# A change to a kernel

A Trainium2 kernel in Tile. Each change is traced through the code before it is run; then its result is given, and at the end why.

## The inputs

From the reference program:

~~~python
D_MODEL = 2048
BATCH = 1
SEQ = 512
DEPTH = 1
N_META = 16
CONV_K = 4
GDN_HEADS = 8
GDN_DK = 128
GDN_DV = 128
GDN_CHUNK = 64
GLA_HEADS = 4
GLA_DK = 128
GLA_DV = 256
GLA_CHUNK = 16
GLA_GATE_RANK = 16
GLA_GATE_NORMALIZER = 16.0
GDN_QK = GDN_HEADS * GDN_DK
GDN_V = GDN_HEADS * GDN_DV
GLA_QK = GLA_HEADS * GLA_DK
GLA_V = GLA_HEADS * GLA_DV
MIX_WIDTH = GDN_V + GLA_V
D_FF = -(-8 * D_MODEL // (3 * 256)) * 256
IN_SPLITS = (2 * GDN_QK + GDN_V, GDN_V, GDN_HEADS, GDN_HEADS, GLA_QK, GLA_QK, GLA_V, GLA_V, GLA_GATE_RANK)
D_IN = sum(IN_SPLITS)
IN_OFFSETS = tuple(int(i) for i in np.cumsum(IN_SPLITS)[:-1])
NORM_EPS = 1e-6
kernel_name = "hybrid_gdn_gla_meta_block"
_first_inputs = setup_inputs
_narrow_inputs = setup_inputs
~~~

The reference program's inputs, by name, type and shape:

~~~text
x: float32 [1, 512, 2048]
meta_tokens: float32 [16, 2048]
attn_norm_w: float32 [1, 2048]
w_in: float32 [1, 2048, 7200]
gdn_conv_w: float32 [1, 4, 3072]
gdn_a_log: float32 [1, 8]
gdn_dt_bias: float32 [1, 8]
gdn_norm_w: float32 [1, 128]
gla_gate_w2: float32 [1, 16, 512]
gla_gate_b: float32 [1, 512]
gla_norm_w: float32 [1, 256]
w_out: float32 [1, 2048, 2048]
ffn_norm_w: float32 [1, 2048]
w_gate: float32 [1, 2048, 5632]
w_up: float32 [1, 2048, 5632]
w_down: float32 [1, 5632, 2048]
final_norm_w: float32 [2048]
~~~

## The kernel

This version passes the check below. Parts that the changes do not touch are left out, as marked.

~~~python
import math
from contextlib import ExitStack
import concourse.bass as bass
import concourse.tile as tile
from concourse import mybir
from concourse.masks import make_identity
from concourse._compat import with_exitstack
F32 = mybir.dt.float32
F32R = mybir.dt.float32r
I32 = mybir.dt.int32
AF = mybir.ActivationFunctionType
ALU = mybir.AluOpType
AX = mybir.AxisListType.X
PSUM = bass.MemoryType.PSUM
DRAM = bass.MemoryType.DRAM
P = 128
D = 2048
KT = D // P
NM = 16
T = 512
NT = T // P
L = NM + T
HL = L // 2
DFF = 5632
EPS = 1e-6
GH, DK = 8, 128
LH = 4
O_Q, O_K, O_V, O_Z, O_A = 0, 1024, 2048, 3072, 4096
O_LQ, O_LK, O_LV, O_LR, O_LO = 4112, 4624, 5136, 6160, 7184
NCH = 5
AR = 21
TB = 11
RAW = 2
WB = 3
DMA_NS = (500, 3500)
SEM_NS = 200
WARM = 9
ORDER = "q0 k0 a0 v0 q1 k1 v1 q2 k2 v2 q3 k3 v3 Q0 V0 V1 Q1 V2 V3 z0 z1 z2 z3 R0 R1 R2 R3"
ZC = 1
EAGER = 1
LATE = 3
SPARE = 2
LIM = 6500
SP_CONV = 2
SP_GLA = 2
SQ = 1
# ... lines 47 to 52 stand in the diff
    now = 0.0
    last = None
    dma = 0.0
    chain = 0.0
class Paced:
    def __init__(self, eng, clock, fixed, rate):
        self.eng, self.clock, self.fixed, self.rate = eng, clock, fixed, rate
        self.end = 0.0
    def __getattr__(self, name):
        f, ck = getattr(self.eng, name), self.clock
        def issue(*args, **kw):
            out = kw.get("out", args[0] if args else None)
            if name == "dma_start":
                ck.dma = max(ck.dma + DMA_NS[0], ck.chain + DMA_NS[1])
            elif self.rate is None:
                n = math.prod(out.shape[1:])
                cost = n / 2.4 * (1 if kw.get("rhs", out).dtype == F32R else 4) + 4
                ck.now += cost
                ck.chain = max(ck.chain, ck.now) + SEM_NS
            elif hasattr(out, "shape"):
                hop = SEM_NS - 60 if ck.last is not self else 0
                ck.last = self
                self.end = max(self.end, ck.now, ck.chain + hop) + self.fixed + math.prod(out.shape[1:]) / self.rate
# ... lines 76 to 79 left out
def tile_block(
    ctx: ExitStack, tc: tile.TileContext,
    x, meta, attn_w, w_in, conv_w, a_log, dt_bias, gdn_w, w2, gate_b, gla_w,
    w_out, ffn_w, w_gate, w_up, w_down, final_w, out,
):
    nc = tc.nc
    clock = Clock()
    V, A, G, PE, SP = (Paced(*a) for a in (
        (nc.vector, clock, 80, 0.96), (nc.scalar, clock, 170, 1.4), (nc.gpsimd, clock, 200, 0.8),
        (nc.tensor, clock, 0, None), (nc.sync, clock, 0, 1.0)))
    mm = PE.matmul
    LN_EXP = "natural_log_exp_and_others"
    def pool(stack, name, **kw):
        return stack.enter_context(tc.tile_pool(name=name, bufs=kw.pop("bufs", 1), **kw))
    const = pool(ctx, "const")
    wp = pool(ctx, "wp")
    psD = pool(ctx, "psD", bufs=4, space=PSUM)
    psM = pool(ctx, "psM", bufs=4, space=PSUM)
    dram = pool(ctx, "dram", bufs=2, space=DRAM)
    sMx, sAr, sNB, sNA = ExitStack(), ExitStack(), ExitStack(), ExitStack()
    mx = pool(sMx, "mx")
# ... lines 101 to 103 left out
    def pd(name):
        return psD.tile([P, 512], F32, name=name, tag="d")
    def pm(name):
        return psM.tile([P, 512], F32, name=name, tag="m")
    live, promised = [0], [0]
# ... lines 109 to 111 left out
    def tb(name, dt=F32):
        return mx.tile([P, 2, P], dt, name=name, tag="b", bufs=TB)
# ... lines 114 to 117 left out
    tasks = []
# ... lines 119 to 124 left out
        clock.chain = clock.now
    def step(t):
        clock.chain = clock.now
        clock.dma = 0.0
# ... lines 129 to 133 left out
    def spawn(gen):
        tasks.append([gen, 0])
    def drain():
        while tasks:
            clock.now += 500
            tick()
    def need(ok):
        stop = clock.now + 1e6
        while not ok():
            assert clock.now < stop
            clock.now += 200
            tick()
    hooks = []
    flags = set()
    def until(f):
        while f not in flags:
# ... lines 150 to 158 left out
    held = {}
    def acquire(tag, n=1):
        while held.get(tag, 0) >= n:
            yield
        held[tag] = held.get(tag, 0) + 1
    def release(tag):
        held[tag] -= 1
    granules = []
# ... lines 167 to 170 left out
    def fetch(i, eng=A):
        grow(i)
        while state["dma"] <= min(i, len(granules) - 1):
            g = granules[state["dma"]]
            g["raw"] = wp.tile([P, g["kk"], g["cols"]], F32, name="raw", tag="raw", bufs=RAW)
# ... lines 176 to 178 left out
    def split(i):
        grow(i)
        while state["split"] <= min(i, len(granules) - 1):
# ... lines 182 to 184 left out
            raw = g.pop("raw")
# ... lines 186 to 188 left out
            h = wp.tile([P, g["kk"], g["cols"]], F32R, name="wh", tag="wh", bufs=WB)
            l = wp.tile([P, g["kk"], g["cols"]], F32R, name="wl", tag="wl", bufs=WB)
            A.copy(out=h, in_=raw)
            V.tensor_tensor(out=l, in0=raw, in1=h.bitcast(F32), op=ALU.subtract)
            g["w"] = (h, l)
    def run_granules(a, b):
        for i in range(a, b):
            g = granules[i]
            split(i + WB - 2)
            fetch(i + WB + RAW - 2)
            for n, u in enumerate(g["units"]):
                u(*g["w"])
                clock.chain = clock.now
                if n == (5 if hooks else 0):
                    split(i + WB - 1)
                if hooks:
                    hooks.pop(0)()
                else:
                    tick()
            split(i + WB - 1)
            g.pop("w", None)
            if g["after"]:
                g["after"]()
    A.preload_act_table_set(LN_EXP)
    ident = const.tile([P, P], F32, name="ident")
    make_identity(nc, ident)
    onesR = const.tile([P, P], F32R, name="onesR")
    ones = onesR.bitcast(F32)
    one_c = const.tile([P, 1], F32, name="one_c")
    V.memset(one_c, 1.0)
    V.tensor_copy(out=onesR, in_=one_c.to_broadcast([P, P]))
    eps_c = const.tile([P, 1], F32, name="eps_c")
    V.memset(eps_c, EPS)
    eps_q = const.tile([P, 1], F32, name="eps_q")
    V.memset(eps_q, EPS * DK)
    colA = const.tile([P, P], F32, name="colA")
    colB = const.tile([P, 8], F32, name="colB")
    rowsA, rowsB = mx.tile([P, P], F32, name="rowsA"), tb("rowsB")
    rowsB = flat(rowsB)[:, 0:P]
    mt = [mx.tile([P, 4, 2, P], F32, name="nt", tag="nt", bufs=2).rearrange("p a b c -> p (a b c)") for _ in range(2)]
    A.dma_start(out=rowsA[96:112], in_=attn_w.rearrange("o (r c) -> (o r) c", c=P))
    A.dma_start(out=rowsA[112:128], in_=ffn_w.rearrange("o (r c) -> (o r) c", c=P))
    A.dma_start(out=rowsA[0:96], in_=conv_w.rearrange("o i (t c) -> (o i t) c", c=P))
    for g in range(2):
        A.dma_start(out=mt[g][0:NM], in_=meta[:, 1024 * g:1024 * g + 1024])
# ... lines 234 to 246 stand in the diff
    z128 = mx.tile([P, 2, P], F32, name="z128")
    idd = dram.tile([33, 32], F32, name="idd", tag="idd", bufs=1)
    ntms = [mx.tile([32, 2, 32], F32, name=f"ntm{i}") for i in range(2)]
    def t_consts():
        G.affine_select(out=tri, in_=ones, pattern=[[1, P]], compare_op=ALU.is_ge, fill=0.0, base=0,
                        channel_multiplier=-1)
        G.tensor_tensor(out=suR, in0=ones, in1=tri, op=ALU.subtract)
        V.memset(hi64, 0.0)
        V.memset(hi64[64:128], 1.0)
        V.memset(rowm, 1.0)
        V.memset(rowm[:, 0:1], 0.0)
        V.memset(rowm[0:NM, 0:1], 1.0)
        for t in [z64, z128] + ntms:
            G.memset(t, 0.0)
        yield
        def blocks(dst, step, w):
            n, m = dst.shape[1:]
            G.affine_select(out=dst, in_=ones[:, 0:n * m].rearrange("p (n m) -> p n m", m=m),
                            pattern=[[-step, n], [0, m]], compare_op=ALU.is_ge, fill=0.0, base=0, channel_multiplier=1)
            G.affine_select(out=dst, in_=dst, pattern=[[step, n], [0, m]], compare_op=ALU.is_ge, fill=0.0,
                            base=w - 1, channel_multiplier=-1)
        blocks(bd32.rearrange("p (n m) -> p n m", m=32), 32, 32)
        yield
        for s in (1, 2, 4, 8, 16, 32, 64):
            blocks(lm[s].rearrange("p (n s) -> p n s", s=s), 2 * s, s)
            yield
        V.memset(rowsB, 0.0)
        SP.dma_start(out=rowsB[0:1], in_=gdn_w)
        SP.dma_start(out=rowsB[1:3], in_=gla_w.rearrange("o (r c) -> (o r) c", c=P))
        SP.dma_start(out=rowsB[3:7], in_=gate_b.rearrange("o (r c) -> (o r) c", c=P))
        SP.dma_start(out=alog_b, in_=a_log[0].partition_broadcast(P))
        SP.dma_start(out=dtb_b, in_=dt_bias[0].partition_broadcast(P))
        SP.dma_start(out=idd[0:32, :], in_=ident[0:32, 0:32])
        SP.dma_start(out=idd[32:33, :], in_=ident[64:65, 0:32])
        yield
        cps = pm("cps")
        PE.transpose(out=cps[:, 0:P], in_=rowsB, identity=ident)
        V.tensor_copy(out=colB, in_=cps[:, 0:8])
        flags.add("consts")
    def rstd_of(dst, ssq, n):
        A.activation(out=dst, in_=ssq, func=AF.Ln, bias=eps_c[0:ssq.shape[0]], scale=1.0 / n)
        A.activation(out=dst, in_=dst, func=AF.Exp, scale=-0.5)
    def row_bcast(*jobs):
        for _, cols, dg in jobs:
            n, t = cols.shape
            V.tensor_tensor(out=dg[0:n, 0:t * n].rearrange("p (t n) -> p t n", n=n),
                            in0=ident[0:n, None, 0:n].to_broadcast([n, t, n]),
                            in1=cols.unsqueeze(2).to_broadcast([n, t, n]), op=ALU.mult)
        yield
        for dst, cols, dg in jobs:
            n, t = cols.shape
            ps = pm("rb")
            mm(out=ps[:, 0:t * n], lhsT=ones[0:n, :], rhs=dg[0:n, 0:t * n], start=True, stop=True)
            V.tensor_copy(out=dst, in_=ps[:, 0:t * n])
# ... lines 301 to 305 left out
    xv = x.rearrange("b (t p) d -> p (b t) d", p=P)
# ... lines 307 to 314 left out
    def n_meta():
        mps = pm("mps")
        for k in range(KT):
            PE.transpose(out=mps[:, NM * k:NM * k + NM], in_=mt[k // 8][0:NM, P * (k % 8):P * (k % 8) + P],
                         identity=ident[0:NM, 0:NM])
        mtmp = flat(tb("mtmp")).rearrange("p (k c) -> p k c", c=NM)
        V.tensor_tensor(out=mtmp, in0=mps[:, 0:256].rearrange("p (k c) -> p k c", c=NM),
                        in1=aw.unsqueeze(2).to_broadcast([P, KT, NM]), op=ALU.mult)
# ... lines 323 to 327 left out
    def n_tile(k):
        ps = pm("xT")
        for t in range(NT):
            PE.transpose(out=ps[:, P * t:P * t + P], in_=xq[k // 4][t][:, P * (k % 4):P * (k % 4) + P],
                         identity=ident)
        h, l = nk(k)
        A.activation(out=h[:, NM:L], in_=ps, func=AF.Copy, scale=aw[:, k:k + 1])
        V.scalar_tensor_tensor(out=l[:, NM:L], in0=ps, scalar=aw[:, k:k + 1], in1=h[:, NM:L].bitcast(F32),
                               op0=ALU.mult, op1=ALU.subtract)
        n_done[0] = k + 1
    def junk():
        return mx.tile([P, L], F32, name="sg1", tag="sg1", bufs=SG)[:, 0:512]
    def x_sq(g, t):
        A.activation(out=junk(), in_=xq[g][t], func=AF.Square, accum_out=ssq[:, t, g:g + 1])
    def m_sq(g):
        A.activation(out=junk()[0:NM], in_=mt[g // 2][0:NM, 512 * (g % 2):512 * (g % 2) + 512], func=AF.Square,
                     accum_out=ssm4[:, g:g + 1])
    def t_norm():
        V.tensor_reduce(out=rs4, in_=ssq, axis=AX, op=ALU.add)
        V.tensor_reduce(out=ssm, in_=ssm4, axis=AX, op=ALU.add)
        rstd_of(rs4, rs4, D)
        rstd_of(ssm, ssm, D)
        yield
        yield from row_bcast((R1[:, 0:NM], ssm, mx.tile([P, L], F32, name="dg", tag="sg1", bufs=SG)),
                             (R1[:, NM:L], rs4, mx.tile([P, L], F32, name="dg", tag="sq", bufs=SQ)))
        flags.add("R1")
    w_in_v = w_in[0].rearrange("(k p) c -> p k c", p=P)
    def job(loads, evac, full=True, cols=256, mw=P, kk=4, after=None, mid=None, begin=None, hv=None):
        nct = max(1, cols // P)
        hv = hv or ([(0, HL), (HL, L)] if full else [(NM, L)])
        bank = {}
        def unit(ct, k, i):
            def f(wh, wl):
                if k == 0:
                    if ct == 0 and begin:
                        begin()
                    bank[ct] = [pd("dn") for _ in hv]
                w_h, w_l = (w[:, i, mw * ct:mw * ct + mw] for w in (wh, wl))
                need(lambda: k < n_done[0])
                n_h, n_l = nk(k)
                for lhs, mov, pi in ((w_h, n_h, 0), (w_h, n_l, 1), (w_l, n_h, 2)):
                    for hi, (a, b) in enumerate(hv):
                        mm(out=bank[ct][hi][0:mw, 0:b - a], lhsT=lhs, rhs=mov[:, a:b],
                           start=(k == 0 and pi == 0), stop=(k == KT - 1 and pi == 2))
                if k == KT - 1:
                    need(lambda: "R1" in flags)
                    for hi, (a, b) in enumerate(hv):
                        evac(ct, bank[ct][hi][0:mw, 0:b - a], a, b)
            return f
        for g in range(KT // kk):
            granules.append(dict(
                loads=[(w_in_v[:, kk * g:kk * g + kk, c0:c0 + w], c) for c0, w, c in loads], kk=kk, cols=cols,
                units=[unit(ct, kk * g + i, i) for ct in range(nct) for i in range(kk)],
                after=after if g == KT // kk - 1 else mid if g == KT // kk // 2 - 1 else None))
    def r1_evac(dst):
        def ev(ct, ps, a, b):
            V.tensor_tensor(out=dst[ct][:, a:b], in0=ps, in1=R1[0:ps.shape[0], a:b], op=ALU.mult)
        return ev
    tokc = const.tile([P, NCH, 32], F32, name="tokc")
    gT = const.tile([P, NCH, GH], F32, name="gT")
    gTH = const.tile([P, NCH, GH], F32R, name="gTH")
    gTL = const.tile([P, NCH, GH], F32R, name="gTL")
    bT = const.tile([P, NCH, GH], F32, name="bT")
    t1 = const.tile([P, NCH, GH], F32, name="t1")
    t2 = const.tile([P, NCH, GH], F32, name="t2")
# ... lines 393 to 399 stand in the diff
        def split_ab(raw):
            w = wp.tile([P, 8, 64], F32R, name="wab", tag="wh", bufs=WB)
            A.copy(out=w[:, :, 0:32], in_=raw)
            V.tensor_tensor(out=w[:, :, 32:64], in0=raw, in1=w[:, :, 0:32].bitcast(F32), op=ALU.subtract)
            return (w,)
        def unit(k):
            def f(w):
                if k == 0:
                    bank.extend(pd("dn") for _ in hv)
                n_h, n_l = nk(k)
                for rows, mov, first in ((32, n_l, False), (64, n_h, False)) if k else ((64, n_h, True), (32, n_l, False)):
                    for ps, (a, b) in zip(bank, hv):
                        mm(out=ps[0:rows, 0:HL], lhsT=w[:, k % 8, 0:rows], rhs=mov[:, a:b], start=first,
                           stop=(k == KT - 1 and rows == 64))
                if k == KT - 1:
                    for ps, (a, b) in zip(bank, hv):
                        V.tensor_tensor(out=abT[:, a:b], in0=ps[0:64, 0:HL], in1=R1[0:64, a:b], op=ALU.mult)
                    spawn(t_ab())
            return f
        for g in range(2):
            granules.append(dict(
                loads=[(w_in_v[:, 8 * g:8 * g + 8, c0:c0 + 16], c) for c0, c in ((O_LO, 0), (O_A, 16))],
                kk=8, cols=32, split=split_ab, units=[unit(8 * g + i) for i in range(8)], after=None))
    def t_ab():
        yield from until("consts")
        V.memset(tokc, 0.0)
        ps = pm("abt")
        for c in range(NCH):
            PE.transpose(out=ps[0:CS[c], 64 * c:64 * c + 64], in_=abT[:, CO[c]:CO[c] + CS[c]],
                         identity=ident[0:64, 0:64])
        halves = ps[:, 0:64 * NCH].rearrange("p (c x) -> p c x", x=64)
        V.tensor_copy(out=tokc[0:NM, 0, :], in_=halves[0:NM, 0, 0:32])
        V.tensor_copy(out=tokc[:, 1:NCH, :], in_=halves[:, 1:NCH, 0:32])
        V.tensor_tensor(out=tokc[0:NM, 0, :], in0=tokc[0:NM, 0, :], in1=halves[0:NM, 0, 32:64], op=ALU.add)
        V.tensor_tensor(out=tokc[:, 1:NCH, :], in0=tokc[:, 1:NCH, :], in1=halves[:, 1:NCH, 32:64], op=ALU.add)
        bc = lambda ap: ap[:, None, :].to_broadcast([P, NCH, GH])
        V.tensor_tensor(out=t1, in0=tokc[:, :, 16:24], in1=bc(dtb_b), op=ALU.add)
        yield
        A.activation(out=t2, in_=t1, func=AF.Abs)
        A.activation(out=t2, in_=t2, func=AF.Exp, scale=-1.0)
        A.activation(out=t2, in_=t2, func=AF.Ln, bias=one_c)
        A.activation(out=nea, in_=alog_b, func=AF.Exp)
        A.activation(out=bT, in_=tokc[:, :, 24:32], func=AF.Exp, scale=-1.0)
        yield
        V.scalar_tensor_tensor(out=t1, in0=t1, scalar=0.0, in1=t2, op0=ALU.max, op1=ALU.add)
        V.scalar_tensor_tensor(out=t1, in0=t1, scalar=-1.0, in1=bc(nea), op0=ALU.mult, op1=ALU.mult)
        V.tensor_tensor(out=gT, in0=t1, in1=rowm.unsqueeze(2).to_broadcast([P, NCH, GH]), op=ALU.mult)
        V.tensor_scalar(out=bT, in0=bT, scalar1=1.0, scalar2=None, op0=ALU.add)
        V.reciprocal(out=bT, in_=bT)
        V.tensor_copy(out=gTH, in_=gT)
        V.tensor_tensor(out=gTL, in0=gT, in1=gTH.bitcast(F32), op=ALU.subtract)
        yield
        ps = pm("gc")
        for i, m in enumerate((tri, su, ones)):
            mm(out=ps[:, 40 * i:40 * i + 40], lhsT=m, rhs=flat(gT), start=True, stop=True)
        A.activation(out=exg.rearrange("p i c h -> p (i c h)"), in_=ps[:, 0:120], func=AF.Exp)
        V.tensor_scalar(out=neg_egc, in0=exg[:, 0], scalar1=-1.0, scalar2=None, op0=ALU.mult)
# ... lines 457 to 460 left out
        A.activation(out=dst, in_=src, func=AF.Exp, scale=-1.0)
        A.activation(out=dst, in_=dst, func=AF.Ln, bias=one_c)
        A.activation(out=dst, in_=dst, func=AF.Exp, scale=-1.0)
    def t_silu(t, w):
        yield from acquire("sg1", SG)
        sg = mx.tile([P, L], F32, name="sg1", tag="sg1", bufs=SG)[:, 0:w]
        sigmoid(sg, t)
        yield
        V.tensor_tensor(out=t, in0=t, in1=sg, op=ALU.mult)
        release("sg1")
    def squares(t, w):
        sH = mx.tile([P, L], F32R, name="sqH", tag="sqH", bufs=SQ)[:, 0:w]
        sL = mx.tile([P, L], F32R, name="sqL", tag="sqL", bufs=SQ)[:, 0:w]
        sq = mx.tile([P, L], F32, name="sq", tag="sq", bufs=SQ)[:, 0:w]
        A.activation(out=sq, in_=t, func=AF.Square)
        A.copy(out=sH, in_=sq)
        V.tensor_tensor(out=sL, in0=sq, in1=sH.bitcast(F32), op=ALU.subtract)
        return sq, (sH, sL)
    pres = {}
    def gdn_job(j, gi):
# ... lines 481 to 487 left out
        hv = ((NM - 4, 270), (270, L)) if gi == 0 else None
        job([((O_Q, O_K, O_V)[gi] + 256 * j, 256, 0)], ev, begin=begin, hv=hv,
            after=lambda: flags.add(("pre", j, gi)))
    def t_conv(j, gi, h, res):
# ... lines 492 to 499 left out
        A.activation(out=acc, in_=pre[:, o:L], func=AF.Copy, scale=colA[:, t:t + 1])
# ... lines 501 to 507 left out
        if gi < 2:
# ... lines 509 to 511 left out
            hv = ((0, w),) if gi == 0 else ((0, HL), (HL, L))
# ... lines 513 to 634 left out
        SP.dma_start(out=ym, in_=dy[32:34, 0:32].rearrange("x s c -> s x c"))
        yield
        V.transpose(out=flat(xc), in_=flat(yc))
# ... lines 638 to 752 left out
        ps = None
# ... lines 754 to 810 left out
    def t_gla(h):
# ... lines 812 to 831 left out
        A.activation(out=e, in_=e, func=AF.Exp, scale=-1.0)
        A.activation(out=e, in_=e, func=AF.Ln, bias=one_c)
        yield
        V.tensor_tensor(out=F, in0=F, in1=e, op=ALU.subtract)
# ... lines 836 to 839 left out
        ps = pm("sc")
# ... lines 841 to 843 left out
        V.tensor_tensor(out=scv, in0=ps.rearrange("p (c x) -> p c x", x=P),
                        in1=ident[:, None, :].to_broadcast([P, 4, P]), op=ALU.mult)
# ... lines 846 to 850 left out
        while s <= 64:
            lo = 0 if s <= 8 else NM
# ... lines 853 to 855 left out
            ks = kss[0]
# ... lines 857 to 884 left out
        A.activation(out=tot, in_=F[:, NM + P - 1:L:P], func=AF.Exp, scale=1.0 / 16.0)
        A.activation(out=Gx, in_=Gx, func=AF.Exp, scale=1.0 / 16.0)
        A.activation(out=F[:, NM:L], in_=F[:, NM:L], func=AF.Exp, scale=1.0 / 16.0)
        V.tensor_tensor(out=k, in0=k, in1=Gx, op=ALU.mult)
        V.tensor_tensor(out=q, in0=q, in1=F[:, NM:L], op=ALU.mult)
# ... lines 890 to 910 left out
        for c in range(NCH):
            n, o = CS[c], CO[c]
            kt, vf = tok.pop(c)
            if c > 0:
                po = pm("lo")
                for i in range(2):
                    mm(out=po[:, P * i:P * i + P], lhsT=S[:, P * i:P * i + P], rhs=q[:, o - NM:o - NM + P],
                       start=True, stop=False)
                    mm(out=po[:, P * i:P * i + P], lhsT=vf[:, P * i:P * i + P], rhs=sc[:, o - NM:o - NM + P],
                       start=False, stop=True)
            if c < NCH - 1:
                pu = pm("lu")
                mm(out=pu[:, 0:256], lhsT=kt[0:n, 0:P], rhs=vf[0:n], start=True, stop=True)
                if c == 0:
                    V.tensor_copy(out=S, in_=pu[:, 0:256])
                else:
                    V.scalar_tensor_tensor(out=S, in0=S, scalar=tot[:, c - 1:c], in1=pu[:, 0:256],
                                           op0=ALU.mult, op1=ALU.add)
                by_token(c + 1)
            if c > 0:
                for i in range(2):
                    A.copy(out=om[i][:, o - NM:o - NM + P], in_=po[:, P * i:P * i + P])
            yield
        free(3)
        yield from t_norm_o(om)
        spawn(t_gate(8, h))
    sMA, sH, sMB = ExitStack(), ExitStack(), ExitStack()
    mH, mL = [None] * KT, [None] * KT
    def mix_tile(k, pl, stage):
        h, l = (pl.tile([P, T], F32R, name=f"m{q}{k}") for q in "HL")
        SP.dma_start(out=stage, in_=mixd[k])
        def f():
            A.copy(out=h, in_=stage)
            V.tensor_tensor(out=l, in0=stage, in1=h.bitcast(F32), op=ALU.subtract)
            mH[k], mL[k] = h, l
        return f
    def mix_tiles(ks, pl, stage, done):
        pend = []
        ks = list(ks)
        while ks or pend:
            while ks and len(pend) < 3:
                k = ks.pop(0)
                pend.append((mix_tile(k, pl, stage()), clock.now + DMA_NS[1]))
                clock.dma = 0.0
            f, t = pend.pop(0)
            while clock.now < t:
                yield
            f()
            done()
# ... lines 960 to 966 stand in the diff
            yield from room(3, 0)
            yield from mix_tiles(range(8), mixA, stage, lambda: free(1))
        spawn(t_mixA())
    jobs = ORDER.split()
    tiles = dict(q=2, k=2, v=2, a=0, Q=4, V=2, z=2, R=2)
    def next_job():
        gates = [o for o in jobs if o[0] in "zR"]
        ready = [o for o in gates if (("scanned", int(o[1]), ZC) if o[0] == "z" else ("levels", int(o[1]))) in flags]
        others = [o for o in jobs if o[0] not in "zR"]
        if ready and len(ready) >= (EAGER if len(others) > LATE else 9):
            o = ready[0]
        elif others and (not ready or live[0] + promised[0] + tiles[others[0][0]] <= AR - SPARE):
            o = others[0]
        else:
            o = (ready or gates)[0]
        jobs.remove(o)
        promised[0] += tiles[o[0]]
        j = int(o[1])
        if o[0] in "qkv":
            gdn_job(j, "qkv".index(o[0]))
        elif o[0] == "a":
            ab_job()
        elif o[0] == "Q":
            gla_qk_job(j)
        elif o[0] == "V":
            gla_v_job(j)
        else:
            gate_job(0 if o[0] == "z" else 8, j, **(dict() if jobs else dict(mid=low_done)))
        if not jobs:
            state["in"] = len(granules)
# ... lines 997 to 1003 stand in the diff
                    k = 2 * g + i
                    if k == 0:
                        banks[t] = new()
                    ts = slice(P * t, P * t + P)
                    need(lambda: pairs(k))
                    hi, lo = pairs(k)
# ... lines 1010 to 1103 stand in the diff
            rstd_of(r, r, D)
        V.tensor_tensor(out=hv, in0=hv, in1=fwb[:, 512 * cb:512 * cb + 512], op=ALU.mult)
        if cb == 3:
            for c, eng in ((0, V), (1, A), (2, V), (3, A)):
                hv = h[:, t, 512 * c:512 * c + 512]
                if eng is V:
                    V.tensor_scalar(out=hv, in0=hv, scalar1=r, scalar2=None, op0=ALU.mult)
# ... lines 1111 to 1154 stand in the diff
    with tc.manual_schedule():
        load_x(0)
        fetch(0, SP)
        load_x(1)
        fetch(1, SP)
        load_x(2)
        load_x(3)
        warm = pm("warm")
        ones_w = mx.tile([P, L], F32R, name="ones_w", tag="sqH", bufs=SQ)[:, 0:512]
        V.tensor_copy(out=ones_w, in_=one_c.to_broadcast([P, 512]))
        for _ in range(WARM):
            mm(out=warm, lhsT=onesR, rhs=ones_w, start=True, stop=True)
        clock.now = clock.chain = 0.0
        cps = pm("cps")
        PE.transpose(out=cps[:, 0:P], in_=rowsA, identity=ident)
        V.tensor_copy(out=colA, in_=cps[:, 0:P])
        for k in range(2):
            n_tile(k)
        split(0)
# ... lines 1174 to 1176 left out
        squares_left = [lambda g=g, t=t: x_sq(g, t) for g in range(4) for t in range(NT)]
        squares_left[8:8] = [lambda g=g: m_sq(g) for g in range(4)]
        for k in range(4, KT):
            hooks.append(lambda k=k: n_tile(k))
            hooks.append(lambda n=2 if k < 12 else 1: [squares_left.pop(0)() for _ in range(n) if squares_left])
        def start():
            while squares_left:
                squares_left.pop(0)()
            free(16)
            for t in [t_norm(), t_consts()] + [t_pair(j) for j in range(4)]:
                spawn(t)
            tick()
        hooks.append(start)
        for h in range(LH):
            spawn(t_gla(h))
        i = 0
        while jobs or i < state["in"]:
            run_granules(i, i + 1)
            i += 1
        n_in = state["in"]
        run_granules(n_in, n_in + 1)
        drain()
# ... lines 1199 to 1250 stand in the diff
_OUTS = [((1, T, D), 'float32')]
def kernel(**inputs):
    import numpy as _np
    import concourse.bacc as _bacc
    import concourse.tile as _tile
    from concourse import mybir as _mybir
    from concourse.bass_utils import run_bass_kernel_spmd as _run
    nc = _bacc.Bacc("TRN2", target_bir_lowering=False, num_devices=1)
    arrays, args = {}, []
    for name in _INS:
        a = _np.ascontiguousarray(inputs[name])
        arrays[f"in_{name}_dram"] = a
        args.append(nc.dram_tensor(f"in_{name}_dram", a.shape, _mybir.dt.from_np(a.dtype), kind="ExternalInput").ap())
    for i, (shape, dtype) in enumerate(_OUTS):
        dt = _mybir.dt.from_np(_np.dtype(dtype))
        args.append(nc.dram_tensor(f"out_{i}_dram", shape, dt, kind="ExternalOutput").ap())
# ... lines 1267 to 1271 left out
~~~

## The check

Each version is built for the chip and then run in the instruction-level simulator with its race detector on. The run must end, and the outputs must be finite and agree with the reference within bounds. A version can fail by a data race, a semaphore race, a deadlock, NaN or inf, wrong values, a read of memory that it has not written, or a refusal by the build. The simulator fills memory that was never written with NaN and refuses most reads of bytes that still belong to an earlier tile. Tile gives a tile its slot at its first write; tiles of one tag take their slots in the order in which the code first writes them, while other ready work may be reordered; a deadlock over slots is found when the kernel is built.

## Change 1, to the kernel above

~~~diff
--- before.py
+++ after.py
@@ -47,6 +47,10 @@
 SG = 1
 INV = 2
 PTB = 8
+UB = 3
+T4 = 2
+N2S = 24
+KBLK = (12, 12, 10, 6, 4)
 CS = [NM] + [P] * 4
 CO = [0] + [NM + P * i for i in range(4)]
 class Clock:
@@ -234,13 +238,13 @@
     aw = colA[:, 96:112]
     fw = colA[:, 112:128]
     gdnw = colB[:, 0:1]
-    tri = const.tile([P, P], F32, name="tri")
-    suR = const.tile([P, P], F32R, name="suR")
+    tri = mx.tile([P, P], F32, name="tri")
+    suR = mx.tile([P, P], F32R, name="suR")
     su = suR.bitcast(F32)
     hi64 = const.tile([P, 1], F32, name="hi64")
     rowm = const.tile([P, NCH], F32, name="rowm")
-    bd32 = const.tile([P, P], F32, name="bd32")
-    lm = {s: const.tile([P, 64], F32, name=f"lm{s}") for s in (1, 2, 4, 8, 16, 32, 64)}
+    bd32 = mx.tile([P, P], F32, name="bd32")
+    lm = {s: mx.tile([P, 64], F32, name=f"lm{s}") for s in (1, 2, 4, 8, 16, 32, 64)}
     alog_b = const.tile([P, GH], F32, name="alog_b")
     dtb_b = const.tile([P, GH], F32, name="dtb_b")
     z64 = mx.tile([P, 2, P], F32, name="z64")
@@ -393,7 +397,7 @@
     nea = const.tile([P, GH], F32, name="nea")
     exg = const.tile([P, 3, NCH, GH], F32, name="exg")
     neg_egc = const.tile([P, NCH, GH], F32, name="neg_egc")
-    abT = const.tile([64, L], F32, name="abT")
+    abT = mx.tile([64, L], F32, name="abT")
     def ab_job():
         hv = [(0, HL), (HL, L)]
         bank = []
@@ -960,7 +964,7 @@
             yield
     def low_done():
         sNA.close()
-        mixA = pool(sMA, "mixA", side="right")
+        mixA = hbox["mixA"] = pool(sMA, "mixA", side="right")
         def stage():
             return ta("mst", T)
         def t_mixA():
@@ -997,7 +1001,7 @@
             granules.extend(rest)
     w_out_v = w_out[0].rearrange("(k p) c -> p k c", p=P)
     hbox = {}
-    def tok_major(banks, wv, kbase, ktot, cb, pairs, done, new):
+    def tok_major(banks, wv, kbase, ktot, cb, pairs, done, new, used=lambda k: None):
         for g in range(ktot // 2):
             def unit(t, i, g=g):
                 def f(wh, wl):
@@ -1010,94 +1014,193 @@
                     for pi, (lhs, mov) in enumerate(((hi, wh), (lo, wh), (hi, wl))):
                         mm(out=banks[t], lhsT=lhs[:, ts], rhs=mov[:, i, :],
                            start=(k == 0 and pi == 0), stop=(k == ktot - 1 and pi == 2))
+                    if t == NT - 1:
+                        used(k)
                     if k == ktot - 1:
                         done(t, cb, banks[t])
                 return f
             granules.append(dict(
                 loads=[(wv[:, kbase + 2 * g:kbase + 2 * g + 2, 512 * cb:512 * cb + 512], 0)], kk=2, cols=512,
                 units=[unit(t, i) for t in range(NT) for i in range(2)], after=None))
+    places = []
+    def place():
+        pl, tag = places.pop(0)
+        return pl.tile([P, T], F32R, name="pl", tag=tag), (pl, tag)
+    def t_places(n):
+        while len(places) < n:
+            yield
+    def wo_used(k):
+        places.extend([(mix_pool(k), f"m{q}{k}") for q in "HL"])
     ssh = const.tile([P, NT, 4], F32, name="ssh")
+    s1c = const.tile([P, NT], F32, name="s1c")
     r2c = const.tile([P, NT], F32, name="r2c")
     R2 = R1[:, 0:T]
-    n2 = [None] * KT
+    hd = dram.tile([P, NT, D], F32, name="hd", tag="hd", bufs=1)
+    def junk2():
+        return hbox["st"].tile([P, T], F32, name="jk", tag="jk", bufs=3)
     def wo_done(t, cb, ps):
         need(lambda: ("h", cb) in flags)
-        hv = hbox["h"][:, t, 512 * cb:512 * cb + 512]
+        hv = hbox["h"][cb][:, t, :]
         V.tensor_tensor(out=hv, in0=hv, in1=ps, op=ALU.add)
-        A.activation(out=hbox["jk"](), in_=hv, func=AF.Square,
-                     accum_out=ssh[:, t, cb:cb + 1])
-    def n2_tile(k, pl):
-        hH = pl.tile([P, T], F32R, name="n2H", tag="n2")
-        hL = pl.tile([P, T], F32R, name="n2L", tag="n2")
-        ps = pm("hT")
-        for t in range(NT):
-            PE.transpose(out=ps[:, P * t:P * t + P], in_=hbox["h"][:, t, P * k:P * k + P], identity=ident)
-        A.activation(out=hH, in_=ps, func=AF.Copy, scale=fw[:, k:k + 1])
-        V.scalar_tensor_tensor(out=hL, in0=ps, scalar=fw[:, k:k + 1], in1=hH.bitcast(F32),
-                               op0=ALU.mult, op1=ALU.subtract)
-        n2[k] = (hH, hL)
-    def t_n2(ks, pl):
-        yield
-        for k in ks:
-            n2_tile(k, pl)
-            yield
+        A.activation(out=junk2(), in_=hv, func=AF.Square, accum_out=ssh[:, t, cb:cb + 1])
+    def t_h(cb):
+        h = hbox["h"][cb] = hbox["up"].tile([P, NT, T], F32, name="h", tag="h", bufs=2)
+        for i in range(0, NT, 2):
+            A.dma_start(out=h[:, i:i + 2, :], in_=xv[:, i:i + 2, T * cb:T * cb + T])
+            yield
+        flags.add(("h", cb))
+    B = [None] * (KT // 2)
+    def t_scale():
+        s = s1c
+        rstd_of(s, ssh[:, :, 0], T)
+        dg = hbox["dg"] = hbox["up"].tile([P, NT, P], F32, name="dgs", tag="dgs")
+        V.tensor_tensor(out=dg, in0=ident[:, None, :].to_broadcast([P, NT, P]),
+                        in1=s.unsqueeze(2).to_broadcast([P, NT, P]), op=ALU.mult)
+        yield
+    def t_n2(cb):
+        h = hbox["h"][cb]
+        yield
+        if cb == 0:
+            yield from t_scale()
+        for j in (2 * cb, 2 * cb + 1):
+            bt = hbox["up"].tile([P, 4, 256], F32, name="bt", tag="t4", bufs=T4)
+            for i in range(2):
+                k = 2 * j + i
+                ps = pm("hT")
+                c = 128 * (k % 4)
+                for t in range(NT):
+                    mm(out=ps[:, P * t:P * t + P], lhsT=h[:, t, c:c + P], rhs=hbox["dg"][:, t, :], start=True, stop=True)
+                A.activation(out=bt[:, 2 * i:2 * i + 2, :], in_=ps, func=AF.Copy, scale=fw[:, k:k + 1])
+            b12, b11, b22, b21 = (bt[:, i, :] for i in range(4))
+            yield
+            rt = hbox["up"].tile([P, 4, 256], F32, name="rt", tag="t4", bufs=T4)
+            q, r1, r2, r3 = (rt[:, i, :] for i in range(4))
+            V.tensor_tensor(out=r1, in0=b11, in1=b12, op=ALU.subtract)
+            V.tensor_tensor(out=r2, in0=b22, in1=r1, op=ALU.subtract)
+            V.tensor_tensor(out=q, in0=b21, in1=r2, op=ALU.subtract)
+            V.scalar_tensor_tensor(out=r3, in0=b22, scalar=-1.0, in1=b12, op0=ALU.mult, op1=ALU.subtract)
+            yield from t_places(7)
+            pl = [place() for _ in range(7)]
+            todo = list(zip(pl, (b11, b21, b22, q, r1, r2, r3)))
+            for part in (todo[:3], todo[3:]):
+                for (p_, _), src in part:
+                    A.copy(out=p_[:, 0:256], in_=src)
+                for (p_, _), src in part:
+                    V.tensor_tensor(out=p_[:, 256:512], in0=src, in1=p_[:, 0:256].bitcast(F32), op=ALU.subtract)
+                yield
+            B[j] = pl
+        if cb < 3:
+            SP.dma_start(out=hd[:, :, T * cb:T * cb + T], in_=h)
+            if cb < 2:
+                yield from t_h(cb + 2)
+        else:
+            SP.dma_start(out=hd[:, :, T * cb:T * cb + T], in_=h)
+            V.tensor_reduce(out=r2c, in_=ssh, axis=AX, op=ALU.add)
+            rstd_of(r2c, r2c, D)
+            V.reciprocal(out=s1c, in_=s1c)
+            V.tensor_tensor(out=r2c, in0=r2c, in1=s1c, op=ALU.mult)
+            yield
+            yield from row_bcast((R2, r2c, junk2()))
+            flags.add("R2")
     for cb in range(4):
-        tok_major({}, w_out_v, 0, KT, cb, lambda k: mH[k] and (mH[k], mL[k]), wo_done, lambda: pd("wo"))
+        tok_major({}, w_out_v, 0, KT, cb, lambda k: mH[k] and (mH[k], mL[k]), wo_done, lambda: pd("wo"),
+                  wo_used if cb == 3 else lambda k: None)
     n_wo = len(granules)
     w_gate_v = w_gate[0].rearrange("(k p) c -> p k c", p=P)
     w_up_v = w_up[0].rearrange("(k p) c -> p k c", p=P)
     w_dn_v = w_down[0].rearrange("(k p) c -> p k c", p=P)
-    NB = DFF // 512
-    acts = {}
-    def up_half(b, c0):
-        sgs = {}
-        for which, wv in enumerate((w_gate_v, w_up_v)):
-            bank = {}
-            def done(ct, which, ps, last):
-                fp = hbox["fp"]
-                if which == 0:
-                    sg = sgs[ct] = fp.tile([P, T], F32, name="sg", tag="sg", bufs=3)
-                    V.tensor_tensor(out=sg, in0=ps, in1=R2, op=ALU.mult)
-                    A.activation(out=sg, in_=sg, func=AF.Silu)
-                    if last:
-                        A.preload_act_table_set(LN_EXP)
-                else:
-                    u = fp.tile([P, T], F32, name="u", tag="u", bufs=2)
-                    V.tensor_tensor(out=u, in0=ps, in1=R2, op=ALU.mult)
-                    V.tensor_tensor(out=u, in0=u, in1=sgs[ct], op=ALU.mult)
-                    aH = fp.tile([P, T], F32R, name="aH", tag="aH", bufs=8)
-                    aL = fp.tile([P, T], F32R, name="aL", tag="aL", bufs=8)
-                    A.copy(out=aH, in_=u)
-                    V.tensor_tensor(out=aL, in0=u, in1=aH.bitcast(F32), op=ALU.subtract)
-                    acts.setdefault(b, []).append((aH, aL))
-            for g in range(4):
-                def unit(ct, k, i, which=which, bank=bank, done=done):
-                    def f(wh, wl):
-                        if k == 0:
-                            bank[ct] = pd("gu")
-                        need(lambda: n2[k])
-                        w_h, w_l = (w[:, i, P * ct:P * ct + P] for w in (wh, wl))
-                        for pi, (lhs, mov) in enumerate(((w_h, n2[k][0]), (w_h, n2[k][1]), (w_l, n2[k][0]))):
-                            mm(out=bank[ct], lhsT=lhs, rhs=mov, start=(k == 0 and pi == 0),
-                               stop=(k == KT - 1 and pi == 2))
-                        if k == KT - 1:
+    KD = DFF // P
+    NU = DFF // 128
+    actd = dram.tile([KD, P, T], F32, name="actd", tag="actd", bufs=1)
+    late = []
+    def split_up(raw):
+        r = raw.rearrange("p (j q) (m c) -> p j (q m) c", q=2, m=2)
+        a21, a11, a22, a12 = (r[:, :, i, :] for i in range(4))
+        up = hbox["up"]
+        ah = up.tile([P, 2, 3, P], F32R, name="ah", tag="ah", bufs=UB)
+        al = up.tile([P, 2, 3, P], F32R, name="al", tag="al", bufs=UB)
+        sh = wp.tile([P, 2, 4, P], F32R, name="sh", tag="wh", bufs=WB)
+        sl = wp.tile([P, 2, 4, P], F32R, name="sl", tag="wl", bufs=WB)
+        s = up.tile([P, 2, 4, P], F32, name="us", tag="us")
+        A.copy(out=ah, in_=r[:, :, 1:4, :])
+        V.tensor_tensor(out=s[:, :, 0:2, :], in0=r[:, :, 1:3, :], in1=r[:, :, 0:1, :].to_broadcast([P, 2, 2, P]),
+                        op=ALU.subtract)
+        V.tensor_tensor(out=s[:, :, 2, :], in0=s[:, :, 1, :], in1=a11, op=ALU.add)
+        V.tensor_tensor(out=s[:, :, 3, :], in0=a12, in1=s[:, :, 2, :], op=ALU.subtract)
+        A.copy(out=sh, in_=s)
+        V.tensor_tensor(out=al, in0=r[:, :, 1:4, :], in1=ah.bitcast(F32), op=ALU.subtract)
+        V.tensor_tensor(out=sl, in0=s, in1=sh.bitcast(F32), op=ALU.subtract)
+        return [[(ah[:, j, i, :], al[:, j, i, :]) for i in range(3)]
+                + [(sh[:, j, i, :], sl[:, j, i, :]) for i in range(4)] for j in range(2)],
+    PRODUCTS = (((5, 5), (2, 1)), ((3, 6), (4, 4)), ((1, 3), (6, 2)), ((0, 0),))
+    sgs = {}
+    def up_block(n):
+        banks = []
+        wv, c0 = (w_gate_v, w_up_v)[n % 2], 256 * (n // 2)
+        def evac():
+            up = hbox["up"]
+            two_ = lambda ps: ps.rearrange("p (a b) -> p a b", a=2)
+            ba, bb, bc, bd = banks
+            if n % 2 == 0:
+                sgs[0] = up.tile([P, 2, 4, 256], F32, name="cu", tag="h", bufs=2)
+            cu = sgs[0][:, n % 2]
+            p1 = up.tile([P, 1, 256], F32, name="p1", tag="p1")
+            A.copy(out=p1[:, 0, :], in_=bd[:, 0:256])
+            V.tensor_tensor(out=cu[:, 0:4:3, :], in0=p1.to_broadcast([P, 2, 256]), in1=two_(ba), op=ALU.add)
+            V.tensor_tensor(out=cu[:, 1:3, :], in0=cu[:, 0:1, :].to_broadcast([P, 2, 256]), in1=two_(bb), op=ALU.add)
+            V.tensor_tensor(out=cu[:, 0, :], in0=cu[:, 1, :], in1=bb[:, 256:512], op=ALU.add)
+            V.tensor_tensor(out=cu[:, 1:3, :], in0=cu[:, 1:3, :], in1=two_(bc), op=ALU.add)
+            cu = cu.rearrange("p (m h) c -> p m (h c)", m=2)
+            if n % 2 == 0:
+                need(lambda: "R2" in flags)
+                V.tensor_tensor(out=cu, in0=cu, in1=R2.unsqueeze(1).to_broadcast([P, 2, T]), op=ALU.mult)
+                A.activation(out=cu, in_=cu, func=AF.Silu)
+                if n == NU - 2:
+                    A.preload_act_table_set(LN_EXP)
+            else:
+                V.tensor_tensor(out=cu, in0=cu, in1=sgs[0][:, 0].rearrange("p (m h) c -> p m (h c)", m=2), op=ALU.mult)
+                SP.dma_start(out=actd[n - 1:n + 1].rearrange("k p t -> p k t"), in_=cu)
+        for g in range(4):
+            def unit(i, b, g=g):
+                def f(w):
+                    j = 2 * g + i
+                    if j == 0:
+                        if n == 1 and b == 0:
                             need(lambda: "R2" in flags)
-                            done(ct, which, bank[ct], c0 == DFF - 256 and ct == 1)
-                    return f
-                granules.append(dict(
-                    loads=[(wv[:, 4 * g:4 * g + 4, c0:c0 + 256], 0)], kk=4, cols=256,
-                    units=[unit(ct, 4 * g + i, i) for ct in range(2) for i in range(4)], after=None))
+                        banks.append((pd if n % 2 == 0 else pm)("ub"))
+                    need(lambda: B[j])
+                    for half, (wi, bi) in enumerate(PRODUCTS[b]):
+                        (wh, wl), x_ = w[i][wi], B[j][bi][0]
+                        out = banks[b][:, 256 * half:256 * half + 256]
+                        for pi, (lhs, mov) in enumerate(((wh, x_[:, 0:256]), (wh, x_[:, 256:512]), (wl, x_[:, 0:256]))):
+                            mm(out=out, lhsT=lhs, rhs=mov, start=(j == 0 and half == 0 and pi == 0),
+                               stop=(j == KT // 2 - 1 and half == len(PRODUCTS[b]) - 1 and pi == 2))
+                    if n == NU - 1 and b == 3:
+                        places.extend(p_ for _, p_ in B[j])
+                    if late and (j, b) == (0, 3):
+                        late.pop(0)()
+                return f
+            granules.append(dict(
+                loads=[(wv[:, 4 * g:4 * g + 4, c0:c0 + 256], 0)], kk=4, cols=256, split=split_up,
+                units=[unit(i, b) for i in range(2) for b in range(4)],
+                after=(lambda: late.append(evac)) if g == 3 else None))
+    for n in range(NU):
+        up_block(n)
+    n_up = len(granules)
     ssf = const.tile([P, NT, 4], F32, name="ssf")
     rf = const.tile([P, NT], F32, name="rf")
     ov = out.rearrange("b (t p) d -> p (b t) d", p=P)
+    acts = {}
+    lw = {}
     def dn_done(t, cb, ps):
-        hv = hbox["h"][:, t, 512 * cb:512 * cb + 512]
-        V.tensor_tensor(out=hv, in0=hv, in1=ps, op=ALU.add)
+        need(lambda: "h" in flags)
+        hv = hbox["hf"][:, t, 512 * cb:512 * cb + 512]
+        V.scalar_tensor_tensor(out=hv, in0=ps, scalar=r2c[:, t:t + 1], in1=hv, op0=ALU.mult, op1=ALU.add)
     def dn_last(t, cb, ps):
-        h, fwb = hbox["h"], hbox["fwb"]
+        h, fwb = hbox["hf"], hbox["fwb"]
         dn_done(t, cb, ps)
         hv = h[:, t, 512 * cb:512 * cb + 512]
-        A.activation(out=hbox["jk"](), in_=hv, func=AF.Square, accum_out=ssf[:, t, cb:cb + 1])
+        A.activation(out=junk2(), in_=hv, func=AF.Square, accum_out=ssf[:, t, cb:cb + 1])
         r = rf[:, t:t + 1]
         if cb == 3:
             V.tensor_reduce(out=r, in_=ssf[:, t, :], axis=AX, op=ALU.add)
@@ -1111,44 +1214,44 @@
                 else:
                     A.activation(out=hv, in_=hv, func=AF.Copy, scale=r)
                 SP.dma_start(out=ov[:, t, 512 * c:512 * c + 512], in_=hv)
-    def down(b):
-        for cb in range(4):
-            tok_major({}, w_dn_v, 4 * b, 4, cb, lambda k: acts[b][k], dn_done, lambda: pm("dwn"))
-    for b in range(NB):
-        up_half(b, 512 * b)
-        up_half(b, 512 * b + 256)
-        if b > 0:
-            down(b - 1)
-    lw = {}
-    def t_last():
+    def t_stream(what):
         pend = []
-        todo = [(k, cb) for cb in range(4) for k in range(4)]
-        while todo or pend:
-            while todo and len(pend) < 3:
-                k, cb = todo.pop(0)
-                raw = hbox["fp"].tile([P, T], F32, name="lraw", tag="sg", bufs=3)
-                A.dma_start(out=raw, in_=w_dn_v[:, 4 * (NB - 1) + k, 512 * cb:512 * cb + 512])
-                pend.append((raw, k, cb, clock.now + DMA_NS[1]))
+        what = list(what)
+        while what or pend:
+            while what and len(pend) < 3:
+                src, dst, key = what.pop(0)
+                raw = junk2()
+                A.dma_start(out=raw, in_=src)
+                pend.append((raw, dst, key, clock.now + DMA_NS[1]))
                 clock.dma = 0.0
-            raw, k, cb, t = pend.pop(0)
+            raw, dst, key, t = pend.pop(0)
             while clock.now < t:
                 yield
-            h, l = (hbox["n2"][8 * cb + 2 * k + q].tile([P, T], F32R, name="wl", tag="n2") for q in range(2))
+            yield from t_places(2)
+            (h, ph), (l, pl) = place(), place()
             A.copy(out=h, in_=raw)
             V.tensor_tensor(out=l, in0=raw, in1=h.bitcast(F32), op=ALU.subtract)
-            lw[k, cb] = h, l
-            yield
+            dst[key] = h, l, ph, pl
+            yield
+    kb = [sum(KBLK[:i]) for i in range(len(KBLK) + 1)]
+    LK = kb[-2]
+    for k0, k1 in zip(kb[:-2], kb[1:-1]):
+        def used(k, k0=k0):
+            places.extend(acts[k0 + k][2:])
+        for cb in range(4):
+            tok_major({}, w_dn_v, k0, k1 - k0, cb, lambda k, k0=k0: (k0 + k in acts) and acts[k0 + k][0:2], dn_done,
+                      lambda: pd("dwn"), used if cb == 3 else lambda k: None)
     def run_last():
         for t in range(NT):
             ts = slice(P * t, P * t + P)
             for cb in range(4):
                 ps = pm("dwn")
-                for k in range(4):
-                    wh, wl = lw[k, cb]
-                    hi, lo = acts[NB - 1][k]
+                for k in range(LK, KD):
+                    wh, wl = lw[k, cb][0:2]
+                    hi, lo = acts[k][0:2]
                     for pi, (lhs, mov) in enumerate(((hi, wh), (lo, wh), (hi, wl))):
-                        mm(out=ps, lhsT=lhs[:, ts], rhs=mov, start=(k == 0 and pi == 0),
-                           stop=(k == 3 and pi == 2))
+                        mm(out=ps, lhsT=lhs[:, ts], rhs=mov, start=(k == LK and pi == 0),
+                           stop=(k == KD - 1 and pi == 2))
                 dn_last(t, cb, ps)
     rest = granules[:]
     granules.clear()
@@ -1199,52 +1302,46 @@
         sNB.close()
         sAr.close()
         sMx.close()
-        hp = hbox["hp"] = pool(sH, "hp")
-        n2a = pool(sH, "n2a", bufs=24)
-        mixB = pool(sMB, "mixB")
-        h = hbox["h"] = hp.tile([P, NT, D], F32, name="h")
-        def jk():
-            return hp.tile([P, 512], F32, name="jk", tag="jk", bufs=3)
-        hbox["jk"] = jk
+        n2p = pool(sH, "n2p")
+        hbox["st"] = pool(sH, "st")
+        mixB = pool(sH, "mixB")
+        sU = ExitStack()
+        hbox["up"] = pool(sU, "up")
+        hbox["h"] = {}
+        places.extend((n2p, f"n{i}") for i in range(N2S))
         def t_mixB():
-            yield from mix_tiles(range(8, KT), mixB, jk, lambda: None)
+            yield from mix_tiles(range(8, KT), mixB, junk2, lambda: None)
+            yield from t_h(0)
+            yield 5000
+            yield from t_h(1)
+        mix_pool = lambda k: hbox["mixA"] if k < 8 else mixB
+        spawn(t_mixB())
+        for cb in range(4):
+            run_granules(n_in + max(1, 8 * cb), n_in + 8 * cb + 8)
+            spawn(t_n2(cb))
+        run_granules(n_in + n_wo, n_in + n_up - 4)
+        spawn(t_stream([(actd[k], acts, k) for k in range(LK)]
+                       + [(actd[k], acts, k) for k in range(LK, KD)]
+                       + [(w_dn_v[:, k, 512 * cb:512 * cb + 512], lw, (k, cb)) for cb in range(4) for k in range(LK, KD)]))
+        run_granules(n_in + n_up - 4, n_in + n_up)
+        while late:
+            late.pop(0)()
+        sU.close()
+        dp = pool(sH, "dp")
+        h = hbox["hf"] = dp.tile([P, NT, D], F32, name="hf")
+        fwb = hbox["fwb"] = dp.tile([P, D], F32, name="fwb")
+        def t_hf():
             for cb in range(4):
-                for i in range(0, NT, 2):
-                    A.dma_start(out=h[:, i:i + 2, 512 * cb:512 * cb + 512],
-                                 in_=xv[:, i:i + 2, 512 * cb:512 * cb + 512])
-                    yield
-                flags.add(("h", cb))
-                yield 5000
-        spawn(t_mixB())
-        for cb in range(3):
-            run_granules(n_in + max(1, 8 * cb), n_in + 8 * cb + 8)
-            spawn(t_n2(range(4 * cb, 4 * cb + 4), n2a))
-        run_granules(n_in + 24, n_in + n_wo)
-        drain()
-        sMB.close()
-        sMA.close()
-        sF = ExitStack()
-        n2b = pool(sF, "n2b", bufs=8)
-        fp = hbox["fp"] = pool(sF, "fp")
-        fwb = hbox["fwb"] = fp.tile([P, D], F32, name="fwb")
-        hbox["n2"] = [n2a] * 24 + [n2b] * 8
-        def t_n2b():
-            yield from t_n2(range(12, 16), n2b)
-            V.tensor_reduce(out=r2c, in_=ssh, axis=AX, op=ALU.add)
-            rstd_of(r2c, r2c, D)
-            yield
-            yield from row_bcast((R2, r2c, jk()))
-            flags.add("R2")
+                A.dma_start(out=h[:, :, 512 * cb:512 * cb + 512], in_=hd[:, :, 512 * cb:512 * cb + 512])
+                yield
+            flags.add("h")
             A.dma_start(out=fwb, in_=final_w.partition_broadcast(P))
-        t = [t_n2b(), 1]
-        tasks.append(t)
-        run_granules(n_in + n_wo, len(granules) - 8)
-        spawn(t_last())
-        run_granules(len(granules) - 8, len(granules))
+        spawn(t_hf())
+        run_granules(n_in + n_up, len(granules))
         drain()
         run_last()
-        sF.close()
         sH.close()
+        sMA.close()
 _INS = ['x', 'meta_tokens', 'attn_norm_w', 'w_in', 'gdn_conv_w', 'gdn_a_log', 'gdn_dt_bias', 'gdn_norm_w',
         'gla_gate_w2', 'gla_gate_b', 'gla_norm_w', 'w_out', 'ffn_norm_w', 'w_gate', 'w_up', 'w_down',
         'final_norm_w']
~~~

### Trace

**Step 1. Inventory, in diff order.**
- Constants: `UB = 3`, `T4 = 2`, `N2S = 24`, `KBLK = (12, 12, 10, 6, 4)`.
- `tri`, `suR`, `bd32`, `lm` and `abT` move from `const` to `mx`.
- `low_done` records `hbox["mixA"]`.
- `tok_major` gains `used(k)`, called at `t == NT - 1`.
- New free list `places` with `place`, `t_places` and `wo_used`; new `s1c`, DRAM `hd`, and `junk2` in pool `st`.
- `t_h`, `t_scale` and `t_n2` replace `n2_tile`. Tags are `h` (2), `dgs` (1) and `t4` (2); PSUM use is `pm("hT")`.
- `split_up`, `PRODUCTS` and `up_block` compute gate and up by seven products. Tags are `ah`/`al` (3), `us`, `p1`, and `cu` under `h`; banks alternate between `pd` and `pm`; `late` delays `evac`.
- DRAM `actd`, `t_stream` and the down projection in K blocks; `dn_done` scales by `r2c`.
- The main tail has new pools `n2p`, `st`, `up` and `dp`; `mixB` moves to `sH`.

**Step 2. Moved constants.** Do later phases read `tri`, `lm` or `abT` after `sMx.close()`? The new tail uses `ident`, `fw`, `eps_c` and `R1`, none of them moved. The printed readers of the moved tiles belong to the in-projection phase, which ends with `drain()`.

**Step 3. Algebra.** `r` orders (q, m) as a21, a11, a22, a12, so row 2 is m=0 and row 1 is m=1. `bt` orders b12, b11, b22, b21, so column 2 is tokens 0-255.
- Weights: w0..w6 = a11, a22, a12, s0=a11-a21, s1=a22-a21, s2=s1+a11, s3=a12-s2.
- Moving operands: 0..6 = b11, b21, b22, q, r1=b11-b12, r2=b22-r1, r3=-b22-b12.
- cu[0] = a11·b11+s2·r2+s0·r3+s1·r1. The a11 terms cancel, a22 leaves b22 and a21 leaves b12: C22 at (m0, low).
- cu[1] = a11·b11+s2·r2+s0·r3+a22·q = a21·b11+a22·b21: C21.
- cu[2] = a11·b11+s2·r2+s1·r1+s3·b22 = a11·b12+a12·b22: C12.
- cu[3] = a11·b11+a12·b21: C11. All four places match `"p (m h) c"`.

**Step 4. PSUM flags.** Two halves share a bank; only `j == 0 and half == 0 and pi == 0` starts. The Trainium skill's PSUM page says the first matmul's flag clears the whole bank's bits and an unflagged write onto a clear bit overwrites. Half 1 therefore begins by overwriting, then accumulates. In `hT`, four start=True products occupy disjoint columns and none accumulates later.

**Step 5. Banks and `late`.** Block 0 takes four `pd` banks. Block 1 takes four `pm` banks; would `hT` or `rb` still need one? `need(lambda: "R2" in flags)` precedes its first bank, and R2 is set at the end of `t_n2(3)`. Block n is evacuated in block n+1 at (0, 3), before block n+2 wants the same pool. Every VectorE instruction in `evac` has at most one PSUM tensor.

**Step 6. Scaling.** B carries s1. Gate is multiplied by R2 = rstd/s1, and `dn_done` multiplies the product by `r2c` once for the unscaled up factor. `s1c` is inverted only after `dg` is built.

**Step 7. `actd` read before its store?** Rows 42 and 43 are stored by the final `evac`. The stream starts before the last block, yet each item consumes two places. All 56 places (24+32) hold B; the last block returns 56, enough for 28 items plus at most three prefetches. Row 42 cannot be requested before `late` is flushed.

**Step 8. Space.** n2p 49152, st 6144, mixB 32768, mixA 32768 and wp 32768 make 153600. For `up`: h 16384, dgs 2048, t4 8192, ah+al 18432, us 4096, p1 1024 = 50176. The sum is 203776 of about 212992, leaving 9216 for `const`. Its visible tiles come to roughly 4 KiB; some are left out, so the total cannot be formed exactly. `dp` needs 40960, less than `up`.

**Step 9. Places against the `t4` tag.** Start: 24 places.
- `t_n2(0)`: j=0 and j=1 take 14, leaving 10; then `t_h(2)` runs.
- `t_n2(1)`: j=2 takes 7, leaving 3. For j=3 it writes `bt3` and `rt3`, filling both `t4` slots, then stops at `yield from t_places(7)` with three places.
- Nothing returns a place in cb 2, because `used` is a no-op there. `wo_used` acts only in cb 3, and the sum reaches 7 only at the eighth unit (t=3, i=1) of its first granule.
- Still unissued for `bt3`: `A.copy(out=p_[:, 0:256], in_=src)` for b11, b21 and b22, and the later subtractions.

**Step 10. Can another task ask for `t4` meanwhile?** `spawn(t_n2(2))` follows cb 2, before any cb 3 place is returned. It has one `yield`, then allocates `bt4` from `tag="t4", bufs=T4` and issues its activation; its own `t_places` comes later and does not protect this write. Its `h` was loaded by `t_h(2)`. No `acquire("t4")` guards the tag. Units tick once each, so about seven ticks pass before the places suffice, and two steps are enough. The body of `tick` is left out; yet tasks blocked by a bare `yield`, as in `acquire`, must let others progress.

**Step 11. Consequence.** `bt4` needs the slot of `bt3`. That slot frees only after ScalarE copies that the code issues later, while `bt4` is itself written by a ScalarE activation. The Trainium skill's PSUM page gives the ScalarE queue as strict FIFO. Under `tc.manual_schedule()`, if code order is kept, the write waits for readers behind it: a cycle over slots.

**Step 12. The `h` ring.** `t_h(3)` follows `t_n2(1)` and takes h[1]'s slot after its readers. The supply of 3+28 places before the last cb 3 granule would suffice for it. This ring closes without a cycle; only `t4` stays open.

**Step 13. Weighing.** Algebra, flags, banks and DRAM order hold. The one structural fault is two `t4` slots held across a wait while `t_n2(2)` writes a third tile. It depends on the unseen `tick` letting that task step and on code order being kept, both likely. The forecast is a deadlock over slots found at build, with a tight space total as the lesser risk.

Verdict before the run: it deadlocks (chance of passing: 42 in 100).

### Result

The version deadlocked.

~~~text
DeadlockException: Deadlock detected!
Tile bt_10292 (needed by I-10298, InstActivation from kernel.py::81) is waiting for a slot of tag 't4' of pool 'up' (bufs=2); all of that tag's slots are held by bt_10081, rt_10103.
If the tiles on a line above must be live at the same time, raise bufs= for their tag or give some of them another tag.
  line 1364, in kernel: with _tile.TileContext(nc) as tc:
~~~

## Trying a fix

Steps 9 to 11 found this fault: `bt_10081` and `rt_10103` hold both slots of `t4` (bufs=2), and `bt_10292`, written by activation I-10298, waits for one. A repair must keep a second `t_n2` from writing before the first one's copies are issued; two more slots would strain SBUF.

~~~diff
--- before.py
+++ after.py
@@ -1064,4 +1064,5 @@
             yield from t_scale()
         for j in (2 * cb, 2 * cb + 1):
+            yield from acquire("t4")
             bt = hbox["up"].tile([P, 4, 256], F32, name="bt", tag="t4", bufs=T4)
             for i in range(2):
@@ -1090,4 +1091,5 @@
                 yield
             B[j] = pl
+            release("t4")
         if cb < 3:
             SP.dma_start(out=hd[:, :, T * cb:T * cb + T], in_=h)
~~~

One `t_n2` at a time now owns both `t4` slots, from its first write until its last subtraction is issued. `t_n2(1)` keeps its turn across j, gets seven places in the first granule of cb 3, and frees `t_n2(2)`. The 56 places still cover eight j, and `t_h(3)` still comes before the last granule. No space is added. The left-out `tick` and the tight SBUF total remain the risks. Chance of passing: 80 in 100.

The patched version passed the check.

The run confirms that a lock on `t4`, from the write of `bt` to the last subtraction, cures the fault; the patched version was not run on a chip. It gives up the chance that a later `t_n2` fills its `bt` while an earlier one is between its yields. Both hunks form one lock, tested together. Taking the seven places ahead of `bt` is another place to mend, but untested and dependent on the left-out `tick`.

## Why change 1 failed

The deciding rule is the message's own: two slots cannot serve a third tile while both are held. That the third write precedes the readers that would free a slot comes from the code. Before the change `n2_tile` had no `yield`: it wrote its tiles and issued all its instructions in one call, and its 24 slots of `n2` held the 24 tiles of the first 12 k, so no task was suspended while another needed its slots.

On a chip. The build stops while the instructions are being ordered, so no program exists and nothing reaches a chip.

The trace in hindsight. The forecast of a deadlock was right. Steps 9 to 11 decided it. Recounted: 24 - 14 - 7 = 3 places, with 7 reached at the eighth unit; 153600 + 50176 = 203776 bytes, leaving about 9,000 of about 212,800; 8 × 7 = 56 places; 3 + 28 = 31. The result settles the doubt of step 10, which rested on the left-out body of `tick`: another task did get its turn. The patched version keeps the same pools and passes, so the space doubt of step 8 closes for the check, as do the `h` ring of step 12 and the algebra of step 3.

To carry over. When generator tasks share a tag and one suspends for a resource while holding all its slots, list which other task that uses the tag can run before that resource returns, and whether it writes the tag before its own wait. A lock that spans from the first write to the last reader is one way to keep such a task out.
